# A change to a kernel

A Trainium2 kernel in Tile. Each change is traced through the code before it is run; then its result is given, and at the end why.

## The inputs

From the reference program:

~~~python
D_MODEL = 1024
BATCH = 1
SEQ = 2048
DEPTH = 2
CHUNK = 64
QBLK = 128
HEAD_DIM = 64
NORM_EPS = 1e-6
A_HEADS = 4
A_QK_WIDTH = A_HEADS * 2 * HEAD_DIM
A_VDIM = 2 * HEAD_DIM
A_WIDTH = A_HEADS * A_VDIM
B_HEADS = 8
B_WIDTH = B_HEADS * HEAD_DIM
C_HEADS = 8
C_KV_HEADS = 2
C_GROUP = C_HEADS // C_KV_HEADS
C_WIDTH = C_HEADS * HEAD_DIM
C_KV_WIDTH = C_KV_HEADS * HEAD_DIM
WINDOW = 128
WIN_CHUNKS = WINDOW // CHUNK
D_HEADS = 8
D_WIDTH = D_HEADS * HEAD_DIM
D_LEFT_CHUNKS = 8
D_BAND = (D_LEFT_CHUNKS + 1) * CHUNK
REL_MAX = 256
REL_SIZE = REL_MAX + CHUNK
EVEN_SPLITS = (A_QK_WIDTH, A_QK_WIDTH, A_WIDTH, A_WIDTH, B_WIDTH, B_WIDTH, B_WIDTH, B_WIDTH, B_HEADS)
ODD_SPLITS = (C_WIDTH, C_KV_WIDTH, C_KV_WIDTH, C_WIDTH, D_WIDTH, D_WIDTH, D_WIDTH, D_WIDTH)
P_EVEN = sum(EVEN_SPLITS)
P_ODD = sum(ODD_SPLITS)
MIX_EVEN = A_WIDTH + B_WIDTH
MIX_ODD = C_WIDTH + D_WIDTH
kernel_name = "hybrid_chunk_causal_attn_trunk"
_drawn_inputs = setup_inputs
def setup_inputs(seed: int = 0) -> dict:
    key = jax.random.key(seed)
    ne = (DEPTH + 1) // 2
    no = DEPTH // 2
    ks = jax.random.split(key, 23)
    def nrm(k, shape, s):
        return s * jax.random.normal(k, shape, jnp.float32)
    def gain(k, shape):
        return 1.0 + 0.1 * jax.random.normal(k, shape, jnp.float32)
    return {
        "x": jax.random.normal(ks[0], (BATCH, SEQ, D_MODEL), jnp.float32),
        "even_ln_g": gain(ks[1], (ne, D_MODEL)),
        "even_w_in": nrm(ks[2], (ne, D_MODEL, P_EVEN), D_MODEL ** -0.5),
        "even_w_out": nrm(ks[3], (ne, MIX_EVEN, D_MODEL), MIX_EVEN ** -0.5),
        "a_q_norm_g": gain(ks[4], (ne, HEAD_DIM)),
        "a_k_norm_g": gain(ks[5], (ne, HEAD_DIM)),
        "a_lambda_q1": nrm(ks[6], (ne, HEAD_DIM), 0.1),
        "a_lambda_k1": nrm(ks[7], (ne, HEAD_DIM), 0.1),
        "a_lambda_q2": nrm(ks[8], (ne, HEAD_DIM), 0.1),
        "a_lambda_k2": nrm(ks[9], (ne, HEAD_DIM), 0.1),
        "a_subln_g": gain(ks[10], (ne, A_VDIM)),
        "b_q_norm_g": gain(ks[11], (ne, HEAD_DIM)),
        "b_k_norm_g": gain(ks[12], (ne, HEAD_DIM)),
        "b_forget_bias": 3.0 + nrm(ks[13], (ne, B_HEADS), 0.5),
        "odd_ln_g": gain(ks[14], (no, D_MODEL)),
        "odd_w_in": nrm(ks[15], (no, D_MODEL, P_ODD), D_MODEL ** -0.5),
        "odd_w_out": nrm(ks[16], (no, MIX_ODD, D_MODEL), MIX_ODD ** -0.5),
        "c_q_norm_g": gain(ks[17], (no, HEAD_DIM)),
        "c_k_norm_g": gain(ks[18], (no, HEAD_DIM)),
        "c_sinks": nrm(ks[19], (no, C_HEADS), 0.5),
        "d_q_norm_g": gain(ks[20], (no, HEAD_DIM)),
        "d_k_norm_g": gain(ks[21], (no, HEAD_DIM)),
        "d_rel_bias": nrm(ks[22], (no, D_HEADS, REL_SIZE), 0.5),
    }
def setup_inputs(seed=0):
    import zlib
    import numpy as np
    out = dict(_drawn_inputs(seed))
    spreads = {}
    factors = {'a_lambda_q1': 6.566,
     'a_lambda_k2': 8.0,
     'b_q_norm_g': 5.909,
     'b_k_norm_g': 6.595,
     'odd_ln_g': 2.875,
     'c_q_norm_g': 6.991,
     'c_k_norm_g': 6.98,
     'c_sinks': 8.0,
     'd_q_norm_g': 8.0,
     'd_k_norm_g': 8.0,
     'd_rel_bias': 3.949}
    for name, (base, spread) in spreads.items():
        noise = np.random.default_rng([zlib.crc32(name.encode()), seed]).standard_normal(out[name].shape)
        drawn = base * np.exp(spread * noise) if base else spread * noise
        out[name] = jnp.asarray(drawn.astype(out[name].dtype))
    for name, factor in factors.items():
        out[name] = (out[name] * factor).astype(out[name].dtype)
    return out
~~~

## The kernel

This version passes the check below. Parts that the changes do not touch are left out, as marked.

~~~python
import math
from contextlib import ExitStack
import concourse.bass as bass
import concourse.tile as tile
from concourse import mybir
from concourse._compat import with_exitstack
from concourse.masks import make_identity
F32 = mybir.dt.float32
F32R = mybir.dt.float32r
F16 = mybir.dt.float16
BF16 = mybir.dt.bfloat16
I32 = mybir.dt.int32
AF = mybir.ActivationFunctionType
ALU = mybir.AluOpType
AX = mybir.AxisListType
P = 128
SEQ = 2048
DM = 1024
NT = SEQ // P
KB = DM // P
EPS = 1e-6
# ... lines 22 to 27 stand in the diff
        self.st, self.x, self.p, self.q, self.v, self.ahead = st, x, p, q, v, ahead
    def t(self):
        def run():
            for g in [self.st[k] for k in ("fink", "fin") if k in self.st]:
                for _ in g:
                    pass
        return [(0.4, run)]
def merge(streams):
    order = []
    for si, (lo, hi, pieces) in enumerate(streams):
        total = sum(c for c, _ in pieces) or 1.0
        at = 0.0
        for pi, (c, f) in enumerate(pieces):
            order.append((lo + (hi - lo) * (at + 0.5 * c) / total, si, pi, f))
            at += c
    for _, _, _, f in sorted(order, key=lambda o: o[:3]):
        f()
class Trunk:
    def __init__(self, ctx, tc, t):
        self.ctx, self.tc, self.nc, self.t = ctx, tc, tc.nc, t
# ... lines 48 to 59 stand in the diff
        self.pT = pool("pT", 2, space=bass.MemoryType.PSUM)
        self.pO = pool("pO", 1, space=bass.MemoryType.PSUM)
        self.idf = self.const.tile([P, P], F32, name="idf")
        one = self.const.tile([P, 1], F32, name="one")
        nc.vector.memset(one[:], 1.0)
        nc.scalar.activation(one[:], one[:], AF.Exp)
# ... lines 66 to 72 stand in the diff
            nc.sync.dma_start(g[:], t[f"ln{i}"])
# ... lines 74 to 84 stand in the diff
    def split(self, hi, lo, src, hi_eng, lo_eng):
        nc = self.nc
        if hi_eng is nc.scalar:
            nc.scalar.activation(hi, src, AF.Copy)
        else:
# ... lines 90 to 105 stand in the diff
        g = self.const.tile([P, 64], F32, name=name)
# ... lines 107 to 185 stand in the diff
        n = nq + nk
        sq = ap.tile([P, n, 64], F32, tag="sq", name="sq", bufs=1)
        nc.scalar.activation(sq[:].rearrange("p h d -> p (h d)"), z[:, :n * 64], AF.Square)
        ssq = self.sm.tile([P, n], F32, tag="ssq", name="ssq")
        nc.vector.tensor_reduce(out=ssq[:], in_=sq[:], axis=AX.X, op=ALU.add)
# ... lines 191 to 199 left out
        hl = ap.tile([P, n, 2, 64], F32R, tag="hl", name="hl", bufs=2)
        self.split(hl[:, :, 0], hl[:, :, 1], zn, nc.vector, nc.gpsimd)
        yield
        pt = self.pT.tile([P, n, P], F32R, tag="t", name="ptq")
# ... lines 204 to 207 left out
        if nk:
            nc.scalar.activation(kdst, p32[:, nq:], AF.Copy)
        if nq:
            qT = ap.tile([P, 2, nq, P], F32R, tag="qT", name="qT", bufs=2)
            nc.scalar.activation(qT[:, 0], p32[:, :nq], AF.Copy)
# ... lines 213 to 225 stand in the diff
            for kb in range(KB):
# ... lines 227 to 237 stand in the diff
    def v_split(self, z, inv, heads):
        nc = self.nc
        nc.vector.tensor_tensor(out=z, in0=z, in1=inv[:], op=ALU.mult)
        V = self.kvp.tile([P, heads, 2, P // heads], F16, tag="V", name="V", bufs=19)
        self.split(V[:, :, 0], V[:, :, 1], z.rearrange("p (h d) -> p h d", h=heads), nc.scalar, nc.gpsimd)
        return V
    def weights_T(self, w, n, scale=PSC):
        nc, ap = self.nc, self.ap
        hl = ap.tile([P, 2048], F16, tag="ph", name="ph", bufs=3)
        nc.scalar.activation(hl[:, :n], w, AF.Copy, scale=scale)
        nc.vector.scalar_tensor_tensor(out=hl[:, n:2 * n], in0=w, scalar=scale, in1=hl[:, :n], op0=ALU.mult, op1=ALU.subtract)
        pt = ap.tile([P, 16, P], F16, tag="pt", name="pT", bufs=PTB)
        nc.sync.dma_start_transpose(out=pt[:, :2 * n // P], in_=hl[:, :2 * n])
        return pt[:, :2 * n // P].rearrange("p (a b) q -> p a b q", a=2)
# ... lines 252 to 258 stand in the diff
            o = g[:] if len(mul.shape) == 2 else g[:].rearrange("p (h d) -> p h d", h=mul.shape[1])
            nc.gpsimd.tensor_tensor(out=o, in0=o, in1=mul, op=ALU.mult)
        return g
    def qk_row(self, row_st, q, ks, slot, kb0, m, bias, scale, last=None):
# ... lines 263 to 272 left out
        def piece(i, b, n):
            if i == 0:
                state["mx"] = self.sm.tile([P, 8], F32, tag="mx", name="mx")
            if (b - kb0) // 8 >= len(row_st["rows"]):
                row_st["rows"].append((self.ap.tile([P, 1024], F32, tag="row", name="row", bufs=6), min(8, kb0 + m - b)))
            row = row_st["rows"][-1][0]
            c0 = (b - kb0) % 8 * P if kb0 == 0 else (b - kb0) * P
            ps = self.pS.tile([P, 512], F32, tag="s", name="pss")
# ... lines 281 to 284 left out
            for off, nn, bt in bias(b, n):
                c = state["ci"]
                nc.vector.tensor_tensor_reduce(
                    out=row[:, c0 + off:c0 + off + nn], in0=ps[:, off:off + nn], in1=bt, op0=ALU.add, op1=ALU.min,
                    scale=-scale, scalar=state["prev"], accum_out=state["mx"][:, c:c + 1])
# ... lines 290 to 301 left out
        rows = row_st["rows"]
        for i, (row, hm) in enumerate(rows):
# ... lines 304 to 306 left out
    def two_sums(self, st, own=True):
# ... lines 308 to 313 left out
    def heads_av(self, nh, items, r, gate, dst):
        nc, ap = self.nc, self.ap
        st = {}
        def mm(own):
            if "O" not in st:
                st["O"] = self.pO.tile([P, nh, P], F32, tag="o", name="OT")
            O = st["O"]
# ... lines 321 to 324 left out
        def end():
            O = st["O"]
            o = ap.tile([P, nh, 64], F32, tag="oT", name="oT", bufs=2)
# ... lines 328 to 337 left out
        pieces.append((0.0, end))
        return pieces
    def ktile(self, ks, tb):
# ... lines 341 to 347 stand in the diff
        def mk(tb):
            st = {}
            m = tb + 1
            def p():
                def z():
                    if "z" not in st:
                        st["z"] = self.pz.tile([P, 512], F32, tag="z", name="z")
# ... lines 355 to 366 stand in the diff
                        self.forget_gate(st, tb)
                    next(g)
                    vs.append(self.v_split(z[:, 256:384], u["inv"], 1))
                    st["gate"] = self.silu2(z[:, 384:512], self.subg[:])
# ... lines 371 to 373 left out
            def bias(b, n):
# ... lines 375 to 406 left out
            def v():
                def mm(j, n):
                    if j == 0:
                        st["O"] = self.pO.tile([P, 2, P], F32, tag="o", name="OA")
                    O = st["O"]
# ... lines 412 to 416 left out
                def end():
                    O, gate = st["O"], st["gate"]
                    sq = ap.tile([P, P], F32, tag="oT", name="oT", bufs=2)
# ... lines 420 to 424 left out
                    nc.vector.tensor_tensor(out=o[:], in0=o[:], in1=u["sc"][:], op=ALU.mult)
                    nc.scalar.activation(sq[:], o[:], AF.Square, accum_out=ss[:])
                    y = self.rstd(ss[:], 1, P, "x")
                    nc.vector.scalar_tensor_tensor(out=o[:], in0=o[:], scalar=y[:, 0:1], in1=gate[:], op0=ALU.mult, op1=ALU.mult)
                    nc.sync.dma_start(self.mix[0][tb][:, h * P:h * P + P], o[:])
                pieces = [(0.178 * min(4, m - j), lambda j=j: mm(j, min(4, m - j))) for j in range(0, m, 4)]
                pieces.append((0.0, end))
# ... lines 432 to 438 stand in the diff
        bias_t = {}
        def prep(tb):
            if kind == "B":
                if tb % 4 == 0:
                    for h in range(2):
                        b = bias_t[tb // 4, h] = self.bp.tile([P, 512], F32, tag="bias", name="biasB", bufs=9)
# ... lines 445 to 448 left out
        def mk(tb):
# ... lines 450 to 452 left out
            def p():
                def z():
                    if "z" not in st:
                        st["z"] = self.pz.tile([P, 512], F32, tag="z", name="z")
# ... lines 457 to 466 stand in the diff
                    vs.append(self.v_split(z[:, 256:384], us["inv"], 2))
                    st["gate"] = self.silu2(z[:, 384:512], us["sc"][:])
# ... lines 469 to 472 left out
            def bias(h, b, n):
# ... lines 474 to 503 left out
    def relbias(self, h):
        nc = self.nc
        f = self.ap.tile([P, 640], F32, tag="row", name="flip", bufs=6)
        src = self.t["d_rel"][h:h + 1, 0:640]
        nc.sync.dma_start(f[:], bass.AP(tensor=src.tensor, offset=src.offset, ap=[[1, P], [1, 640]]))
        b = self.bp.tile([P, 640], F32, tag="biasD", name=f"biasD{h}", bufs=4)
        for i in range(2):
            ps = self.pS.tile([P, 512], F32, tag="s", name="psb")
            nc.tensor.matmul(ps[:, :320], self.anti[:], f[:, 320 * i:320 * i + 320], start=True, stop=True)
            nc.vector.tensor_copy(b[:, 320 * i:320 * i + 320], ps[:, :320])
# ... lines 514 to 520 stand in the diff
            st = {}
# ... lines 522 to 525 left out
            def p():
# ... lines 527 to 529 left out
                    return st[k]
# ... lines 531 to 537 stand in the diff
                        vs.append(self.v_split(z2[:, 128:256], us["inv"], 2))
                        next(g)
# ... lines 540 to 550 stand in the diff
                    next(g)
                    st["fin"] = g
                return pieces + self.proj(st, lambda: zf("z")[:], W, 512) + [(0.45, post)]
            def q():
                def piece(g2):
                    if g2 == 0:
                        st["row"] = ap.tile([P, 4, w], F32, tag="row", name="rowC", bufs=6)
                        st["st"] = self.sm.tile([P, 4, 3], F32, tag="stC", name="stC", bufs=3)
                    row, sst = st["row"], st["st"]
                    ps = self.pS.tile([P, 2, w], F32, tag="s", name="psC")
# ... lines 561 to 570 left out
                    for i in range(2):
                        g = 2 * g2 + i
                        hh = 4 * kv + g
                        nc.vector.tensor_tensor_reduce(
                            out=row[:, g], in0=ps[:, i], in1=self.biasC[:, off:off + w], op0=ALU.add, op1=ALU.min,
                            scale=-float(2.0 ** (-8.0 * (hh + 1) / 8)),
# ... lines 577 to 584 left out
            def v():
                def wt(g, j):
                    return lambda: st["T"][:, :, g * m + j]
                return self.heads_av(
                    4, [(g, wt(g, j), lambda j=j: vs[kb0 + j][:, kv], j == 0, j == m - 1) for g in range(4) for j in range(m)],
# ... lines 590 to 610 stand in the diff
                    res = st["res"] = self.ap.tile([P, DM], F32, tag="row", name="res", bufs=6)
                    nc.sync.dma_start(res[:], self.t["x"][tb * P:tb * P + P, :] if layer == 0 else self.x1[tb][:])
                pieces.append((0.0, load))
                for n in range(2):
                    def z(n=n):
                        if n not in st:
                            st[n] = self.pz.tile([P, 512], F32, tag="z", name="zo")
                        return st[n][:]
# ... lines 619 to 625 stand in the diff
                return pieces
            return Step(st, x, p)
        return [mk(tb) for tb in range(NT)]
    def forget(self, st):
# ... lines 630 to 637 stand in the diff
        g = self.sm.tile([16, P], F32, tag="fg", name="fg", bufs=1)
        nc.vector.tensor_reduce(out=g[:], in_=ps[0:16, 0:256].rearrange("p (a t) -> p t a", a=2), axis=AX.X, op=ALU.add)
# ... lines 640 to 646 stand in the diff
        nc.vector.scalar_tensor_tensor(out=a[:], in0=y[:], scalar=-1.0, in1=y[:], op0=ALU.mult, op1=ALU.max)
        nc.scalar.activation(a[:], a[:], AF.Exp, scale=-1.0)
        nc.scalar.activation(a[:], a[:], AF.Ln, bias=1.0)
        nc.vector.scalar_tensor_tensor(out=a[:], in0=y[:], scalar=0.0, in1=a[:], op0=ALU.min, op1=ALU.subtract)
# ... lines 651 to 655 left out
        c = self.bp.tile([8, 512], F32, tag="bias", name="fc", bufs=9)
# ... lines 657 to 660 left out
    def forget_constants(self):
        nc, t, c = self.nc, self.t, self.const
        self.ones8 = c.tile([8, 1], F32, name="ones8")
        nc.vector.memset(self.ones8[:], 1.0)
# ... lines 665 to 671 stand in the diff
        nc, t, c = self.nc, self.t, self.const
        v = self.vec = self.ap.tile([P, 912], F32, tag="row", name="vec", bufs=6)
        nc.sync.dma_start(v[:], t["vec"].broadcast_to([P, 912]))
# ... lines 675 to 677 left out
        self.bf = c.tile([P, 8], F32, name="bf")
# ... lines 679 to 700 left out
        it = self.ap.tile([P, 512], I32, tag="row", name="iot", bufs=6)
        f = self.ap.tile([P, 512], F32, tag="row", name="iof", bufs=6)
# ... lines 703 to 709 left out
    def drive(self, steps, events):
        N = len(steps)
        D, XD, TD = 2, 4, 1
        wp, wt, wq, wv = (0, 1), (0, .2), (0, .9), (.4, 1)
# ... lines 714 to 758 left out
        at = 0.0
        for i in range(-XD, N + 1):
# ... lines 761 to 767 left out
            merge([(*wp, paced(timed(get(i + D, "p"), *wp, at, w), slack)), (*wt, get(i + TD, "t")),
                   (*wq, marked(timed(get(i, "q"), *wq, at, w))), (*wv, marked(timed(get(i - 1, "v"), *wv, at, w)))])
            at += w
# ... lines 771 to 784 stand in the diff
        units = []
        def after(anchor, f):
            n = len(nc.cur_bb.bb.instructions)
            f()
            info = mybir.DependencyInfo(mybir.DependencyClass.Sync, mybir.DependencyReason.SCHED_ONLY)
            for i in nc.cur_bb.bb.instructions[n:]:
# ... lines 791 to 854 stand in the diff
        def dist0():
            self.distA = self.bp.tile([P, SEQ - P], F16, name="distA")
            self.diagA = self.bp.tile([P, 4 * P], F32, name="diagA")
            self.ndist(self.diagA[:], 3 * P, self.distA[:], SEQ - P)
            nc.vector.memset(self.diagA[0:64, 4 * P - 64:], NEG)
# ... lines 860 to 871 stand in the diff
            self.bp = stack.enter_context(tc.tile_pool(name="b1", bufs=1))
            self.biasC = self.bp.tile([P, 256], F32, name="biasC")
# ... lines 874 to 889 left out
def lay_out(inputs):
# ... lines 891 to 895 left out
    we, wo = f["even_w_in"][0], f["odd_w_in"][0]
    xT = np.ascontiguousarray(f["x"][0].reshape(NT, P, KB, P).transpose(0, 3, 2, 1).reshape(NT, P, KB * P))
    gains = lambda g: np.ascontiguousarray(g[0].reshape(KB, P).T)
    w0 = [slab(we, sum((r(g * 512 + h * 128, 128) for g in range(4)), [])) for h in range(4)]
    w0 += [slab(we, sum((r(2048 + g * 512 + j * 128, 128) for g in range(4)), [])) for j in range(4)]
    wf = np.ascontiguousarray(we[:, 4096:4104].reshape(KB, P, 8).transpose(1, 0, 2))
    wc = [slab(wo, r(kv * 256, 256) + r(768 + kv * 256, 256)) for kv in range(2)]
    wckv = slab(wo, r(512, 256))
    wd = [slab(wo, sum((r(1280 + g * 512 + j * 128, 128) for g in range(4)), [])) for j in range(4)]
# ... lines 905 to 913 left out
def kernel(**inputs):
# ... lines 915 to 921 left out
    for name, a in lay_out(inputs).items():
        a = _np.ascontiguousarray(a)
        arrays[f"in_{name}_dram"] = a
        args.append(nc.dram_tensor(f"in_{name}_dram", a.shape, _mybir.dt.from_np(a.dtype), kind="ExternalInput").ap())
    args.append(nc.dram_tensor("out_0_dram", (SEQ, DM), F32, kind="ExternalOutput").ap())
# ... lines 927 to 930 left out
~~~

## The check

Each version is built for the chip and then run in the instruction-level simulator with its race detector on. The run must end, and the outputs must be finite and agree with the reference within bounds. A version can fail by a data race, a semaphore race, a deadlock, NaN or inf, wrong values, a read of memory that it has not written, or a refusal by the build. The simulator fills memory that was never written with NaN and refuses most reads of bytes that still belong to an earlier tile. Tile gives a tile its slot at its first write; tiles of one tag take their slots in the order in which the code first writes them, while other ready work may be reordered; a deadlock over slots is found when the kernel is built. The race detector takes semaphore waits and drains, with what follows from them, as order. Queue order serves between TensorE's matmuls and transposes, except in the row-tile case below; on another engine it does not order a compute instruction's write after an earlier compute instruction's read, whatever the distance. It also counts as data races, when nothing orders them, two engines on one PSUM bank and 32-partition quadrant, reads included; two matmuls from different row tiles of one tiling mode into one bank and quadrant; and two Pool instructions in which different Q7 cores both read or both write the same 16 partitions, the cores being counted from each operand's start partition. A wait on an engine's compute instruction covers its earlier compute instructions. Most reads of SBUF or PSUM bytes last written under another tensor's name are refused, padding included.

## Change 1, to the kernel above

~~~diff
--- before.py
+++ after.py
@@ -22,6 +22,7 @@
 NEG = -1e30
 SCRATCH = 1024
 PTB = 6
+RES = frozenset([0, 1] + list(range(2, NT - 2, 2)))
 PSC = 2.0 ** 15
 class Step:
     def __init__(self, st, x, p, q=None, v=None, ahead=9):
@@ -48,12 +49,13 @@
         nc = self.nc
         pool = lambda name, bufs, **k: ctx.enter_context(tc.tile_pool(name=name, bufs=bufs, **k))
         self.const = pool("const", 1)
-        self.wp = pool("wp", 22)
+        self.wp = pool("wp", 11)
         self.xp = pool("xp", 4)
         self.kvp = pool("kvp", 1)
         self.ap = pool("ap", 1)
         self.sm = pool("sm", 6)
         self.vsc = pool("vsc", 2)
+        self.wsc = pool("wsc", 8)
         self.dram = pool("dram", 1, space=bass.MemoryType.DRAM)
         self.pz = pool("pz", 2, space=bass.MemoryType.PSUM)
         self.pS = pool("pS", 3, space=bass.MemoryType.PSUM)
@@ -66,7 +68,6 @@
         make_identity(nc, self.idf[:])
         self.idr = self.const.tile([P, P], F32R, name="idr")
         nc.vector.tensor_copy(self.idr[:], self.idf[:])
-        self.rs = [self.const.tile([P, NT], F32, name=f"rs{i}") for i in range(2)]
         self.lng = []
         for i in range(2):
             g = self.const.tile([P, KB], F32, name=f"lng{i}")
@@ -74,11 +75,14 @@
             self.lng.append(g)
         self.ones = self.const.tile([P, P], BF16, name="ones")
         nc.vector.memset(self.ones[:], 1.0)
+        self.onesf = self.const.tile([P, P], F32, name="onesf")
+        nc.vector.memset(self.onesf[:], 1.0)
         self.mhalf = self.const.tile([P, 8], F32, name="mhalf")
         nc.vector.memset(self.mhalf[:], -0.5)
         def dt_(n, s):
             return [self.dram.tile(s, F32, name=f"{n}{b}") for b in range(NT)]
-        self.xs = [[self.dram.tile([P, 2 * KB * P], F32, name=f"xs{i}_{b}") for b in range(NT)] for i in range(2)]
+        self.xs = [[self.dram.tile([P, 2 * KB * P], F16, name=f"xs{i}_{b}") for b in range(NT)] for i in range(2)]
+        self.xT = [[None] * NT for _ in range(2)]
         self.mix = [dt_("mixa", [P, DM]), dt_("mixb", [P, DM])]
         self.x1 = dt_("x1_", [P, DM])
         self.cumd = [self.dram.tile([8, 512], F32, name=f"cumd{i}") for i in range(4)]
@@ -90,16 +94,16 @@
             hi_eng.tensor_copy(hi, src)
         h = hi.bitcast(F32) if hi.dtype == F32R else hi
         lo_eng.tensor_tensor(out=lo, in0=src, in1=h, op=ALU.subtract)
-    def rstd(self, ssq, n, count, tag, out=None):
+    def rstd(self, ssq, n, count, tag, scale=1.0):
         nc = self.nc
         v = self.sm.tile([P, n], F32, tag=f"v{tag}", name="v")
-        nc.gpsimd.tensor_scalar(out=v[:], in0=ssq, scalar1=1.0 / count, scalar2=EPS, op0=ALU.mult, op1=ALU.add)
+        nc.gpsimd.tensor_scalar(out=v[:], in0=ssq, scalar1=scale ** -2 / count, scalar2=EPS * scale ** -2, op0=ALU.mult, op1=ALU.add)
         y = self.sm.tile([P, n], F32, tag=f"y{tag}", name="y")
         nc.gpsimd.tensor_tensor(out=y[:], in0=v[:], in1=self.mhalf[:, :n], op=ALU.pow)
         q = self.sm.tile([P, n], F32, tag=f"q{tag}", name="q")
         nc.vector.tensor_tensor(out=q[:], in0=y[:], in1=y[:], op=ALU.mult)
         nc.vector.scalar_tensor_tensor(out=q[:], in0=q[:], scalar=-0.5, in1=v[:], op0=ALU.mult, op1=ALU.mult)
-        nc.vector.scalar_tensor_tensor(out=y[:] if out is None else out, in0=q[:], scalar=1.5, in1=y[:], op0=ALU.add, op1=ALU.mult)
+        nc.vector.scalar_tensor_tensor(out=y[:], in0=q[:], scalar=1.5, in1=y[:], op0=ALU.add, op1=ALU.mult)
         return y
     def qk_gain(self, i, name, scale=0.125):
         v = self.vec
@@ -107,79 +111,88 @@
         self.nc.vector.scalar_tensor_tensor(out=g[:], in0=v[:, 128 * i:128 * i + 64], scalar=scale, in1=v[:, 128 * i + 64:128 * i + 128],
                                             op0=ALU.mult, op1=ALU.mult)
         return g
-    def load_w(self, src, n=512, ktag=False, lo_eng=None, gain=None, first=False):
+    def load_w(self, src, gain, n=512, ktag=False, lo_eng=None, raw=None):
         nc = self.nc
         if ktag and n == 512:
-            w = self.kvp.tile([P, 2, 512], F32R, tag="K", name="wk", bufs=5)
-            hi, lo = w[:, 0, :n], w[:, 1, :n]
+            w = self.kvp.tile([P, 2, 512], F16, tag="K", name="wk", bufs=5)
+        elif ktag:
+            w = self.bp.tile([P, 2, 256], F16, tag="wkv", name="wkv", bufs=4)
         elif n == 256:
-            if ktag:
-                w = self.bp.tile([P, 2, 256], F32R, tag="wkv", name="wkv", bufs=4)
+            w = self.wp.tile([P, 2, 256], F16, tag="w", name="wkv")
+        else:
+            w = self.wp.tile([P, 2, 512], F16, tag="w", name="w")
+        hi, lo = w[:, 0], w[:, 1]
+        if raw is None:
+            raw = self.wp.tile([P, 512], F32, tag="wraw", name="wraw", bufs=2)[:, :n]
+            nc.sync.dma_start(raw, src)
+        if lo_eng is nc.vector:
+            nc.scalar.activation(hi, raw, AF.Copy, scale=gain)
+            nc.vector.scalar_tensor_tensor(out=lo, in0=raw, scalar=gain, in1=hi, op0=ALU.mult, op1=ALU.subtract)
+            return hi, lo
+        nc.gpsimd.tensor_scalar(out=raw, in0=raw, scalar1=gain, scalar2=1.0, op0=ALU.mult, op1=ALU.mult)
+        self.split(hi, lo, raw, nc.scalar, nc.gpsimd)
+        return hi, lo
+    def w_squares(self, ssq, raw, gain, junk):
+        self.nc.scalar.activation(junk, raw, AF.Square, scale=1.0 if gain is None else gain, accum_out=ssq)
+    def w_scale(self, ssq, gain):
+        nc = self.nc
+        n = ssq.shape[1]
+        ps = self.pT.tile([P, 8], F32, tag="t", name="psn")
+        nc.tensor.matmul(ps[:, :n], self.onesf[:], ssq, start=True, stop=True)
+        t = self.sm.tile([P, 4], F32, tag="wt", name="wt", bufs=2)
+        nc.vector.tensor_reduce(out=t[:, 0:1], in_=ps[:, :n], axis=AX.X, op=ALU.add)
+        sc = self.wsc.tile([P, 2], F32, tag="sc", name="sc")
+        gs = self.wsc.tile([P, KB], F32, tag="gs", name="gs")
+        self.powers(t[:, 1:2], t[:, 0:1], ((t[:, 2:3], -1, 204), (sc[:, 0:1], 1, 40), (sc[:, 1:2], -1, 214)))
+        if gain is None:
+            nc.vector.tensor_copy(gs[:], t[:, 2:3].broadcast_to([P, KB]))
+        else:
+            nc.vector.tensor_scalar(out=gs[:], in0=gain, scalar1=t[:, 2:3], scalar2=None, op0=ALU.mult)
+        return gs, sc
+    def powers(self, h, ssq, outs):
+        nc = self.nc
+        h = h.bitcast(I32)
+        nc.vector.tensor_scalar(out=h, in0=ssq.bitcast(I32), scalar1=24, scalar2=None, op0=ALU.logical_shift_right)
+        for o, m, b in outs:
+            o = o.bitcast(I32)
+            nc.vector.tensor_scalar(out=o, in0=h, scalar1=m, scalar2=b, op0=ALU.mult, op1=ALU.add)
+            nc.vector.tensor_scalar(out=o, in0=o, scalar1=23, scalar2=None, op0=ALU.logical_shift_left)
+    def norm_x(self, layer, tbs, rows):
+        nc, ap = self.nc, self.ap
+        n = len(rows)
+        ssq = self.sm.tile([P, n], F32, tag="xss", name="xss")
+        hls = [ap.tile([P, 2, DM], F16, tag="ph", name="xhl", bufs=3) for _ in rows]
+        for i, x in enumerate(rows):
+            nc.scalar.activation(hls[i][:, 0].bitcast(BF16), x, AF.Square, accum_out=ssq[:, i:i + 1])
+        r = self.rstd(ssq[:], n, DM, "x", scale=2.0 ** 10)
+        for i, (tb, x, hl) in enumerate(zip(tbs, rows, hls)):
+            nc.scalar.activation(hl[:, 0], x, AF.Copy, scale=r[:, i:i + 1])
+            nc.vector.scalar_tensor_tensor(out=hl[:, 1], in0=x, scalar=r[:, i:i + 1], in1=hl[:, 0], op0=ALU.mult, op1=ALU.subtract)
+            if tb in RES:
+                xt = self.xT[layer][tb] = self.xp.tile([P, 2 * KB, P], F16, tag="xr", name="xr", bufs=len(RES))
             else:
-                w = self.wp.tile([P, 2, 256], F32R, tag="w", name="wkv")
-            hi, lo = w[:, 0], w[:, 1]
-        else:
-            hi = self.wp.tile([P, 512], F32R, tag="w", name="wh")[:, :n]
-            lo = self.wp.tile([P, 512], F32R, tag="w", name="wl")[:, :n]
-        if first:
-            raw = self.bp.tile([P, 512], F32, tag="bias", name="wraw", bufs=9)[:, :n]
-        else:
-            raw = self.wp.tile([P, 512], F32, tag="wraw", name="wraw", bufs=2)[:, :n]
-        nc.sync.dma_start(raw, src)
-        if gain is not None and lo_eng is nc.vector:
-            nc.scalar.activation(hi, raw, AF.Copy, scale=gain)
-            nc.vector.scalar_tensor_tensor(out=lo, in0=raw, scalar=gain, in1=hi.bitcast(F32), op0=ALU.mult, op1=ALU.subtract)
-            return hi, lo
-        if gain is not None:
-            nc.gpsimd.tensor_scalar(out=raw, in0=raw, scalar1=gain, scalar2=1.0, op0=ALU.mult, op1=ALU.mult)
-        self.split(hi, lo, raw, nc.scalar, lo_eng or nc.gpsimd)
-        return hi, lo
-    def row_scale(self, blocks, junk, out):
-        nc = self.nc
-        n = len(blocks)
-        ssq = self.sm.tile([P, n, 2], F32, tag="xss", name="xss")
-        for i, xs in enumerate(blocks):
-            for half, x in enumerate(xs):
-                nc.scalar.activation(x if junk is None else junk, x, AF.Square, accum_out=ssq[:, i, half:half + 1])
-        nc.vector.tensor_tensor(out=ssq[:, :, 0], in0=ssq[:, :, 0], in1=ssq[:, :, 1], op=ALU.add)
-        self.rstd(ssq[:, :, 0], n, DM, "x", out)
-    def transposed(self, xs, dst):
-        nc = self.nc
-        for half, x in enumerate(xs):
-            ps = self.pT.tile([P, 4, P], F32, tag="t", name="psx")
-            for i in range(4):
-                nc.tensor.transpose(ps[:, i], x[:, P * i:P * i + P], self.idf[:])
-            xt = self.ap.tile([P, 4, 2, P], F32R, tag="pt", name="xnT", bufs=PTB)
-            self.split(xt[:, :, 0], xt[:, :, 1], ps[:], nc.scalar, nc.vector)
-            nc.sync.dma_start(dst[:, 1024 * half:1024 * half + 1024], xt[:].bitcast(F32).rearrange("p k a t -> p (k a t)"))
-    def x_tiles(self):
-        xs = [self.xp.tile([P, KB // 2, 2, P], F32R, tag="x", name="x") for _ in range(2)]
-        return [(x[:, :, 0], x[:, :, 1], x) for x in xs]
-    def load_x(self, st, src):
-        st["x"] = self.x_tiles()
-        for i, (_, _, x) in enumerate(st["x"]):
-            self.nc.sync.dma_start(x[:].bitcast(F32).rearrange("p k a t -> p (k a t)"), src[:, 1024 * i:1024 * i + 1024])
-    def split_x(self, st, src, dst, lo_eng):
-        nc = self.nc
-        st["x"] = self.x_tiles()
-        for i, (h, l, x) in enumerate(st["x"]):
-            raw = self.ap.tile([P, KB // 2, P], F32, tag="ph", name="xraw", bufs=3)
-            nc.sync.dma_start(raw[:].rearrange("p k t -> p (k t)"), src[:, 512 * i:512 * i + 512])
-            self.split(h, l, raw[:], nc.vector, lo_eng)
-            nc.sync.dma_start(dst[:, 1024 * i:1024 * i + 1024], x[:].bitcast(F32).rearrange("p k a t -> p (k a t)"))
+                xt = ap.tile([P, 2 * KB, P], F16, tag="pt", name="xt", bufs=PTB)
+            nc.sync.dma_start_transpose(out=xt[:], in_=hl[:].rearrange("p a k -> p (a k)"))
+            if tb not in RES:
+                nc.sync.dma_start(self.xs[layer][tb][:], xt[:].rearrange("p k t -> p (k t)"))
+    def load_x(self, st, layer, tb):
+        x = self.xT[layer][tb]
+        if tb not in RES:
+            x = self.xp.tile([P, 2 * KB, P], F16, tag="x", name="x", bufs=2)
+            self.nc.sync.dma_start(x[:].rearrange("p k t -> p (k t)"), self.xs[layer][tb][:])
+        st["x"] = x
     def proj(self, st, ps, w, n):
         nc = self.nc
         def piece(kb):
-            xh, xl, _ = st["x"][2 * kb // KB]
-            i = kb % (KB // 2)
+            xh, xl = st["x"][:, kb], st["x"][:, KB + kb]
             wh, wl = w[kb]
-            nc.tensor.matmul(ps(), xh[:, i, :], wh, start=(kb == 0), stop=False)
-            nc.tensor.matmul(ps(), xh[:, i, :], wl, start=False, stop=False)
-            nc.tensor.matmul(ps(), xl[:, i, :], wh, start=False, stop=(kb == KB - 1))
+            nc.tensor.matmul(ps(), xh, wh, start=(kb == 0), stop=False)
+            nc.tensor.matmul(ps(), xh, wl, start=False, stop=False)
+            nc.tensor.matmul(ps(), xl, wh, start=False, stop=(kb == KB - 1))
         return [(3 * n * 0.42e-3, lambda kb=kb: piece(kb)) for kb in range(KB)]
-    def evac(self, z, n, layer, tb):
+    def evac(self, z, n, sc):
         zs = self.ap.tile([P, 512], F32, tag="zs", name="zs", bufs=3)
-        self.nc.scalar.activation(zs[:, :n], z[:, :n], AF.Copy, scale=self.rs[layer][:, tb:tb + 1])
+        self.nc.scalar.activation(zs[:, :n], z[:, :n], AF.Copy, scale=sc[:, 0:1])
         return zs
     def qk_prep(self, st, z, nq, nk, gain, kdst, mul=None):
         nc, ap = self.nc, self.ap
@@ -213,13 +226,13 @@
             nc.scalar.activation(qT[0:64, 1], p32[64:128, :nq], AF.Copy)
             nc.scalar.activation(qT[64:128, 1], p32[0:64, :nq], AF.Copy)
             st["q"] = [qT[:, :, s] for s in range(nq)]
-    def v_scale(self, W, c, bias):
+    def v_scale(self, W, wsc, c, adj):
         nc = self.nc
         sq = []
         def square(kb):
             if not sq:
                 sq.append(self.ap.tile([P, KB, P], BF16, tag="ph", name="wsq", bufs=3))
-            w = W[kb][0][:, c:c + P].bitcast(F32)
+            w = W[kb][0][:, c:c + P]
             nc.gpsimd.tensor_tensor(out=sq[0][:, kb], in0=w, in1=w, op=ALU.mult)
         def sums():
             ps = self.pT.tile([P, P], F32, tag="t", name="psw")
@@ -227,11 +240,10 @@
                 nc.tensor.matmul(ps[:], self.ones[:], sq[0][:, kb], start=(kb == 0), stop=(kb == KB - 1))
             t = self.ap.tile([P, P], F32, tag="oT", name="vss", bufs=2)
             nc.vector.tensor_copy(t[:], ps[:])
-            h = self.ap.tile([P, P], I32, tag="oT", name="vsh", bufs=2)
-            nc.vector.tensor_scalar(out=h[:], in0=t[:].bitcast(I32), scalar1=24, scalar2=None, op0=ALU.logical_shift_right)
-            for e, m, b in ((inv, -1, 199), (sc, 1, bias - 72)):
-                nc.vector.tensor_scalar(out=e[:].bitcast(I32), in0=h[:], scalar1=m, scalar2=b, op0=ALU.mult, op1=ALU.add)
-                nc.vector.tensor_scalar(out=e[:].bitcast(I32), in0=e[:].bitcast(I32), scalar1=23, scalar2=None, op0=ALU.logical_shift_left)
+            h = self.ap.tile([P, P], F32, tag="oT", name="vsh", bufs=2)
+            self.powers(h[:], t[:], ((inv[:], -1, 189), (sc[:], 1, 65 + adj)))
+            nc.vector.tensor_scalar(out=inv[:], in0=inv[:], scalar1=wsc()[:, 1:2], scalar2=None, op0=ALU.mult)
+            nc.vector.tensor_scalar(out=sc[:], in0=sc[:], scalar1=wsc()[:, 0:1], scalar2=None, op0=ALU.mult)
         inv = self.vsc.tile([P, P], F32, tag="vi", name="inv")
         sc = self.vsc.tile([P, P], F32, tag="vo", name="vsc")
         return inv, sc, [(0.0, lambda kb=kb: square(kb)) for kb in range(KB)], [(0.5, sums)]
@@ -252,7 +264,7 @@
     def silu2(self, z, mul=None):
         nc = self.nc
         n = z.shape[1]
-        g = self.ap.tile([P, n], F32, tag="gate", name="gate", bufs=8)
+        g = self.ap.tile([P, n], F32, tag="gate", name="gate", bufs=6)
         nc.scalar.activation(g[:], z, AF.Tanh, scale=0.5)
         nc.vector.scalar_tensor_tensor(out=g[:], in0=g[:], scalar=1.0, in1=z, op0=ALU.add, op1=ALU.mult)
         if mul is not None:
@@ -341,7 +353,7 @@
         if tb % 4 == 0:
             ks.append(self.kvp.tile([P, 2, 512], F32R, tag="K", name="kT", bufs=5))
         return ks[tb // 4][:, :, (tb % 4) * P:(tb % 4) * P + P]
-    def unit_A(self, h, W, X):
+    def unit_A(self, h, W, wsc, X):
         nc, ap = self.nc, self.ap
         slope = float(2.0 ** (-8.0 * (h + 1) / 4))
         ks, vs, u = [], [], {}
@@ -355,12 +367,12 @@
                     return st["z"][:]
                 pieces = self.proj(st, z, W, 512)
                 if tb == 0:
-                    u["inv"], u["sc"], a, b = self.v_scale(W, 256, 55 + 72)
+                    u["inv"], u["sc"], a, b = self.v_scale(W, wsc, 256, 0)
                     pieces = a + pieces + b
                 if h == 0:
                     pieces.append((KB * 0.107, lambda: self.forget(st)))
                 def post():
-                    z = self.evac(st["z"], 512, 0, tb)
+                    z = self.evac(st["z"], 512, wsc())
                     kd = self.ktile(ks, tb)
                     g = self.qk_prep(st, z, 2, 2, self.gA[h], kd)
                     if h == 0:
@@ -432,7 +444,7 @@
                 return pieces
             return Step(st, lambda: X(st, tb), p, q, v)
         return [mk(tb) for tb in range(NT)]
-    def unit_BD(self, kind, u, W, X):
+    def unit_BD(self, kind, u, W, wsc, X):
         nc, ap = self.nc, self.ap
         layer = 0 if kind == "B" else 1
         ks, vs, us = [], [], {}
@@ -457,10 +469,10 @@
                     return st["z"][:]
                 pieces = self.proj(st, z, W, 512)
                 if tb == 0:
-                    us["inv"], us["sc"], a, b = self.v_scale(W, 256, 55 + 72 - 16)
+                    us["inv"], us["sc"], a, b = self.v_scale(W, wsc, 256, -16)
                     pieces = a + pieces + b
                 def post():
-                    z = self.evac(st["z"], 512, layer, tb)
+                    z = self.evac(st["z"], 512, wsc())
                     kd = self.ktile(ks, tb)
                     g = self.qk_prep(st, z, 2, 2, self.gB if kind == "B" else self.gD, kd)
                     next(g)
@@ -514,7 +526,7 @@
         nc.vector.memset(b[0:64, 576:640], NEG)
         nc.vector.memset(b[64:128, 0:64], NEG)
         return b
-    def unit_C(self, kv, W, Wkv, KV, X):
+    def unit_C(self, kv, W, wsc, Wkv, wsckv, KV, X):
         nc, ap = self.nc, self.ap
         ks, vs, us = KV
         def mk(tb):
@@ -531,7 +543,7 @@
                 pieces = []
                 if Wkv is not None:
                     def post2():
-                        z2 = self.evac(st["zk"], 256, 1, tb)
+                        z2 = self.evac(st["zk"], 256, wsckv())
                         kd = self.ktile(ks, tb)
                         g = self.qk_prep(st, z2, 0, 2, self.gC, kd)
                         next(g)
@@ -540,11 +552,11 @@
                         st["fink"] = g
                     pieces = self.proj(st, lambda: zf("zk")[:, :256], Wkv, 256)
                     if tb == 0:
-                        us["inv"], us["sc"], a, b = self.v_scale(Wkv, 128, 55 + 72 - 16)
+                        us["inv"], us["sc"], a, b = self.v_scale(Wkv, wsckv, 128, -16)
                         pieces = a + pieces + b
                     pieces.append((0.11, post2))
                 def post():
-                    z = self.evac(st["z"], 512, 1, tb)
+                    z = self.evac(st["z"], 512, wsc())
                     g = self.qk_prep(st, z, 4, 0, self.gC, None, self.islope[:, 4 * kv:4 * kv + 4])
                     next(g)
                     st["gate"] = self.silu2(z[:, 256:512], us["sc"][:, None, 64 * kv:64 * kv + 64].broadcast_to([P, 4, 64]))
@@ -590,21 +602,26 @@
                     lambda: st["st"][:, :, 1], lambda: st["gate"], self.mix[1][tb][:, 256 * kv:256 * kv + 256])
             return Step(st, lambda: X(st, tb), p, q, v)
         return [mk(tb) for tb in range(NT)]
-    def out_proj(self, layer, W, hook, done):
+    def out_proj(self, layer, W, wsc, done):
         nc = self.nc
         def mk(tb):
             st = {}
             def x():
-                hook(tb)
-                st["x"] = self.x_tiles()
-                m = self.ap.tile([P, KB, P], F32, tag="row", name="mixr", bufs=6)
-                mf = m[:].rearrange("p k t -> p (k t)")
-                nc.sync.dma_start(mf, self.mix[layer][tb][:])
-                for half, (h, l, _) in enumerate(st["x"]):
-                    ps = self.pT.tile([P, 4, P], F32, tag="t", name="psm")
-                    for i in range(4):
-                        nc.tensor.transpose(ps[:, i], m[:, 4 * half + i], self.idf[:])
-                    self.split(h, l, ps[:], nc.scalar, nc.vector)
+                ap = self.ap
+                m = ap.tile([P, DM], F32, tag="row", name="mixr", bufs=6)
+                nc.sync.dma_start(m[:], self.mix[layer][tb][:])
+                t = self.sm.tile([P, 6], F32, tag="mt", name="mt")
+                hl = ap.tile([P, 2, DM], F16, tag="ph", name="mhl", bufs=3)
+                nc.scalar.activation(hl[:, 0].bitcast(BF16), m[:], AF.Square, accum_out=t[:, 0:1])
+                inv = t[:, 2:3]
+                self.powers(t[:, 1:2], t[:, 0:1], ((inv, -1, 204), (t[:, 3:4], 1, 60)))
+                st["sc"] = t[:, 4:6]
+                for i in range(2):
+                    nc.vector.tensor_tensor(out=t[:, 4 + i:5 + i], in0=wsc[i]()[:, 0:1], in1=t[:, 3:4], op=ALU.mult)
+                nc.scalar.activation(hl[:, 0], m[:], AF.Copy, scale=inv)
+                nc.vector.scalar_tensor_tensor(out=hl[:, 1], in0=m[:], scalar=inv, in1=hl[:, 0], op0=ALU.mult, op1=ALU.subtract)
+                xt = st["x"] = ap.tile([P, 2 * KB, P], F16, tag="pt", name="xm", bufs=PTB)
+                nc.sync.dma_start_transpose(out=xt[:], in_=hl[:].rearrange("p a k -> p (a k)"))
             def p():
                 pieces = []
                 def load():
@@ -619,7 +636,7 @@
                     def add(n=n):
                         o = st["res"]
                         s = slice(512 * n, 512 * n + 512)
-                        nc.vector.tensor_tensor(out=o[:, s], in0=st[n][:], in1=o[:, s], op=ALU.add)
+                        nc.vector.scalar_tensor_tensor(out=o[:, s], in0=st[n][:], scalar=st["sc"][:, n:n + 1], in1=o[:, s], op0=ALU.mult, op1=ALU.add)
                         if n == 1:
                             done(tb, o)
                     pieces += self.proj(st, z, W[n], 512) + [(0.0, add)]
@@ -630,8 +647,8 @@
         nc = self.nc
         ps = st["f"] = self.pT.tile([P, 512], F32, tag="t", name="psf")
         for kb in range(KB):
-            x = st["x"][2 * kb // KB][2][:, kb % (KB // 2)]
-            nc.tensor.matmul(ps[0:16, 0:256], self.wf[:, kb].rearrange("p a h -> p (a h)"), x.rearrange("p a t -> p (a t)"),
+            x = st["x"][:, kb::KB]
+            nc.tensor.matmul(ps[0:16, 0:256].rearrange("p (a t) -> p a t", a=2), self.wf[:, kb].rearrange("p a h -> p (a h)"), x,
                              start=(kb == 0), stop=(kb == KB - 1))
     def forget_gate(self, st, tb):
         nc, ps = self.nc, st["f"]
@@ -640,7 +657,7 @@
         nc.tensor.transpose(ps[:, 256:272], g[:], self.idf[0:16, 0:16])
         f = self.sm.tile([P, 8], F32, tag="ff", name="ff", bufs=2)
         nc.vector.tensor_reduce(out=f[:], in_=ps[:, 256:272].rearrange("p (a h) -> p h a", a=2), axis=AX.X, op=ALU.add)
-        nc.vector.scalar_tensor_tensor(out=self.fy[:, tb], in0=f[:], scalar=self.rs[0][:, tb:tb + 1], in1=self.bf[:], op0=ALU.mult, op1=ALU.add)
+        nc.vector.scalar_tensor_tensor(out=self.fy[:, tb], in0=f[:], scalar=self.wfsc[:, 0:1], in1=self.bf[:], op0=ALU.mult, op1=ALU.add)
     def log_gates(self):
         nc, y = self.nc, self.fy
         a = self.fa = self.bp.tile([P, NT, 8], F32, tag="bias", name="fa", bufs=9)
@@ -665,7 +682,13 @@
         w = self.bp.tile([P, KB, 8], F32, tag="bias", name="wfr", bufs=9)
         nc.sync.dma_start(w[:], t["wf"])
         nc.vector.tensor_tensor(out=w[:], in0=w[:], in1=self.lng[0][:].unsqueeze(2).broadcast_to([P, KB, 8]), op=ALU.mult)
-        self.wf = c.tile([P, KB, 2, 8], F32R, name="wf")
+        ssq = self.sm.tile([P, 1], F32, tag="wss", name="wfss", bufs=2)
+        junk = self.ap.tile([P, KB * 8], F32, tag="out", name="wfj", bufs=2)
+        wf = w[:].rearrange("p k h -> p (k h)")
+        self.w_squares(ssq[:], wf, None, junk[:])
+        gs, self.wfsc = self.w_scale(ssq[:], None)
+        nc.vector.tensor_scalar(out=wf, in0=wf, scalar1=gs[:, 0:1], scalar2=None, op0=ALU.mult)
+        self.wf = c.tile([P, KB, 2, 8], F16, name="wf")
         self.split(self.wf[:, :, 0], self.wf[:, :, 1], w[:], nc.vector, nc.vector)
         self.fy = c.tile([P, NT, 8], F32, name="fy")
     def constants(self):
@@ -771,14 +794,34 @@
     def run(self):
         nc, tc, t = self.nc, self.tc, self.t
         Ws = {}
-        def want(key, kb, ktag=False, lo_eng=None, first=False):
+        scales = {}
+        def parts(key, kb):
             name, i = key
-            lst = Ws.setdefault(key, [])
             src = t["wckv"][kb] if name == "wckv" else t[name][i, kb]
-            gain = None if name[:2] == "wo" else self.lng[name != "w0"][:, kb:kb + 1]
-            lst.append(self.load_w(src, 256 if name == "wckv" else 512, ktag, lo_eng, gain, first))
+            return src, 256 if name == "wckv" else 512
+        def gains(key):
+            return None if key[0][:2] == "wo" else self.lng[key[0] != "w0"]
+        def want(key, kb, ktag=False, lo_eng=None, raw=None):
+            src, n = parts(key, kb)
+            need(key).append(self.load_w(src, scales[key][0][:, kb:kb + 1], n, ktag, lo_eng, raw))
         def need(key):
             return Ws.setdefault(key, [])
+        def scale_of(key):
+            return lambda: scales[key][1]
+        def squares(key, kb, raw=None):
+            src, n = parts(key, kb)
+            if kb == 0:
+                scales[key] = self.sm.tile([P, KB], F32, tag="wss", name="wss", bufs=2)
+            g = gains(key)
+            junk = raw
+            if raw is None:
+                raw = junk = self.wp.tile([P, 512], F32, tag="wrn", name="wrn", bufs=1)[:, :n]
+                nc.sync.dma_start(raw, src)
+            else:
+                junk = self.ap.tile([P, 512], F32, tag="zs", name="junk", bufs=3)[:, :n]
+            self.w_squares(scales[key][:, kb:kb + 1], raw, None if g is None else g[:, kb:kb + 1], junk)
+            if kb == KB - 1:
+                scales[key] = self.w_scale(scales[key][:], None if g is None else g[:])
         events = {}
         def at(step, f):
             events.setdefault(step, []).append(f)
@@ -791,64 +834,68 @@
                 if "DMA" in type(i).__name__:
                     tc.add_manual_dep(i, anchor.name, info, reason="late")
         def norm0(tbs):
-            blocks = []
+            rows = []
             for tb in tbs:
-                xs = []
-                for half in range(2):
-                    x = self.bp.tile([P, 512], F32, tag="bias", name="x0", bufs=9)
-                    nc.sync.dma_start(x[:], t["x"][tb * P:tb * P + P, 512 * half:512 * half + 512])
-                    xs.append(x[:])
-                blocks.append(xs)
-            self.row_scale(blocks, None, self.rs[0][:, tbs[0]:tbs[-1] + 1])
-        def X0(st, tb):
-            self.split_x(st, t["xT"][tb], self.xs[0][tb], nc.vector if tb < 2 else nc.gpsimd)
-        X = [lambda st, tb, i=i: self.load_x(st, self.xs[i][tb]) for i in range(2)]
+                x = self.ap.tile([P, DM], F32, tag="row", name="x0", bufs=6)
+                nc.sync.dma_start(x[:], t["x"][tb * P:tb * P + P, :])
+                rows.append(x[:])
+            self.norm_x(0, tbs, rows)
+        X = [lambda st, tb, i=i: self.load_x(st, i, tb) for i in range(2)]
         def done0(tb, o):
             nc.sync.dma_start(self.x1[tb][:], o[:])
-            xs = [o[:, :512], o[:, 512:]]
-            junk = self.ap.tile([P, 512], F32, tag="zs", name="junk", bufs=3)
-            self.transposed(xs, self.xs[1][tb])
-            self.row_scale([xs], junk[:], self.rs[1][:, tb:tb + 1])
+            self.norm_x(1, (tb,), [o[:]])
         def done1(tb, o):
             nc.sync.dma_start(t["out"][tb * P:tb * P + P, :], o[:])
         steps = []
         for u in range(4):
-            steps += self.unit_A(u, need(("w0", u)), X[0] if u else X0)
+            steps += self.unit_A(u, need(("w0", u)), scale_of(("w0", u)), X[0])
         for u in range(4):
-            steps += self.unit_BD("B", u, need(("w0", 4 + u)), X[0])
+            steps += self.unit_BD("B", u, need(("w0", 4 + u)), scale_of(("w0", 4 + u)), X[0])
         gap = [Step({}, lambda: None, None) for _ in range(2)]
         steps += gap
         s_o0 = len(steps)
-        nohook = lambda tb: None
-        steps += self.out_proj(0, [need(("wo0", 0)), need(("wo0", 1))], nohook, done0)
+        steps += self.out_proj(0, [need(("wo0", 0)), need(("wo0", 1))], [scale_of(("wo0", i)) for i in range(2)], done0)
         s_c = len(steps)
         KV = ([], [], {})
-        steps += self.unit_C(0, need(("wc", 0)), need(("wckv", 0)), KV, X[1])
-        steps += self.unit_C(1, need(("wc", 1)), None, KV, X[1])
+        steps += self.unit_C(0, need(("wc", 0)), scale_of(("wc", 0)), need(("wckv", 0)), scale_of(("wckv", 0)), KV, X[1])
+        steps += self.unit_C(1, need(("wc", 1)), scale_of(("wc", 1)), None, None, KV, X[1])
         s_d = len(steps)
         for u in range(4):
-            steps += self.unit_BD("D", u, need(("wd", u)), X[1])
+            steps += self.unit_BD("D", u, need(("wd", u)), scale_of(("wd", u)), X[1])
         steps += gap
         s_o1 = len(steps)
-        steps += self.out_proj(1, [need(("wo1", 0)), need(("wo1", 1))], nohook, done1)
+        steps += self.out_proj(1, [need(("wo1", 0)), need(("wo1", 1))], [scale_of(("wo1", i)) for i in range(2)], done1)
         def loads(first, key, start, every=1, ktag=(), lo_eng=None):
             for kb in range(KB):
                 at(first + start + kb * every, lambda kb=kb: want(key, kb, kb in ktag, lo_eng))
         at(20, self.log_gates)
         for i in range(4):
             at(22 + i, lambda i=i: self.cumulate(i))
-        for tbs, step in zip(((0,), (1,), (2, 3), (4, 5, 6, 7), (8, 9, 10, 11), (12, 13, 14, 15)), (1, 1, 2, 4, 8, 11)):
+        for tbs, step in [((1,), 0)] + [((i, i + 1), i) for i in range(2, NT, 2)]:
             at(step, lambda tbs=tbs: norm0(tbs))
+        def norms(first, key):
+            for kb in range(KB):
+                at(first + kb, lambda kb=kb: squares(key, kb))
         for u in range(1, 8):
+            norms(1 if u == 1 else 16 * (u - 1) - 5, ("w0", u))
             loads(16 * (u - 1), ("w0", u), 10 if u == 1 else 4)
+        norms(16 * 7 - 5, ("wo0", 0))
+        norms(16 * 7 + 5, ("wo0", 1))
         loads(16 * 7, ("wo0", 0), 4)
         loads(s_o0 + 1, ("wo0", 1), 0, 0, ktag=(3, 4, 5, 6, 7))
+        norms(s_o0 + 1, ("wckv", 0))
+        norms(s_o0 + 2, ("wc", 0))
         loads(s_c - 1, ("wckv", 0), 1, 0, ktag=(0, 1, 2, 3), lo_eng=nc.vector)
         loads(s_c - 1, ("wc", 0), 1, 0, lo_eng=nc.vector)
+        norms(s_c - 5, ("wc", 1))
         loads(s_c, ("wc", 1), 4)
+        norms(s_c + 11, ("wd", 0))
         loads(s_c + 16, ("wd", 0), 4)
         for u in range(1, 4):
+            norms(s_d + 16 * (u - 1) - 5, ("wd", u))
             loads(s_d + 16 * (u - 1), ("wd", u), 4)
+        norms(s_d + 43, ("wo1", 0))
+        norms(s_d + 53, ("wo1", 1))
         loads(s_d + 48, ("wo1", 0), 4)
         loads(s_o1 + 1, ("wo1", 1), 0, 0, ktag=(3, 4, 5, 6, 7))
         stack = ExitStack()
@@ -860,12 +907,17 @@
         def open0():
             self.bp = stack.enter_context(tc.tile_pool(name="b0", bufs=1))
             dist0()
+            norm0((0,))
+            raws = []
             for kb in range(KB):
-                want(("w0", 0), kb, lo_eng=nc.vector, first=kb > 1)
-                if kb == 2:
-                    self.anchor = nc.cur_bb.bb.instructions[-1]
-                if kb == 0:
-                    steps[0].x()
+                raw = self.bp.tile([P, 512], F32, tag="bias", name="wraw", bufs=9)
+                nc.sync.dma_start(raw[:], parts(("w0", 0), kb)[0])
+                raws.append(raw)
+                squares(("w0", 0), kb, raw[:])
+            self.anchor = nc.cur_bb.bb.instructions[-1]
+            for kb in range(KB):
+                want(("w0", 0), kb, lo_eng=nc.vector, raw=raws[kb][:])
+            steps[0].x()
             self.forget_constants()
         def open1():
             stack.close()
~~~

### Trace

1. Hunks in order, with no judgement.
   - `RES` is added: {0, 1, 2, 4, 6, 8, 10, 12}, 8 members.
   - Pools: `wp` goes from 22 to 11 buffers and `wsc` (8) is added.
   - `rs` is removed. `onesf` is added. DRAM `xs` becomes F16. `xT` holds Python references.
   - `rstd` gains `scale` and loses `out`.
   - `load_w`: hi and lo of one weight block become one F16 tile. Tags are `K`, `wkv`, `w` and `wraw`.
   - New `w_squares`, `w_scale` (PSUM tag `t`, tags `wt`, `sc`, `gs`), `powers` and `norm_x` (tags `xss`, `ph`, `xr`, `pt`). `load_x` uses tag `x`, 2 slots.
   - `proj` indexes a [P, 16, P] F16 tile. `evac` takes a weight scale.
   - `v_scale` multiplies by weight scales. `gate` goes from 8 to 6 slots.
   - `unit_A`, `unit_BD` and `unit_C` receive scale lambdas.
   - `out_proj` transposes by DMA and scales in `add`.
   - `forget`, `forget_gate` and `forget_constants` use F16 and `wfsc`.
   - `run`: `squares`, `norms`, a new schedule and a new `open0`.

2. Constants and `rstd`. The factor `scale ** -2` on the mean and on EPS gives y = 2^10 times the reciprocal root. `norm_x` therefore makes F16 values near 1024 for unit-size inputs, and an outlier of 5 gives about 5120, below F16's maximum of 65504. `w_scale` returns `sc[:, 0:1]` from `h + 40`, against `-h + 204` for the weight gain. The exponents sum to 244 = 2·127 − 10, which cancels the 2^10. `out_proj` uses 204 and 60, which sum to 264 = 254 + 10, and this restores the 2^10 taken off in `sc`. Values close.

3. `v_scale`. Its squares are now of scaled F16 weights. `inv` has offset 189 and `sc` has offset 65 + adj, sum 254 + adj. The factors `wsc()[:, 1:2]` (−h + 214) and `[:, 0:1]` (h + 40) sum to 254. The product of the two scales is 2^adj, as in the old form (199 + bias − 72 = 254 + adj with bias 127 + adj). This closes.

4. Operand legality. `powers` writes int32 through bitcast views of fp32 SBUF tiles, with the operations of the old `v_scale`. `w_scale` reads PSUM `ps` with VectorE as its one tensor input. The matmul takes fp32 `onesf` and fp32 `ssq`, both in SBUF, and all n columns are written before the reduce (n = 8, or 1 for wf). `x = st["x"][:, kb::KB]` gives [P, 2, P], 256 moving columns, which is under the 512 limit. The transposes are issued from sync, with 2-byte data into SBUF, as the Trainium skill's DMA page requires in its table of X-bar constraints.

5. Who writes each scale before it is read? For `("w0", 1)`, `norms` runs at events 1 to 8 and `loads` at 10 to 17. For u = 2, norms run at 11 to 18 and loads at 20 to 27. For wo0/0, norms run at 107 to 114 and loads from 116. For wo0/1, norms run at 117 to 124 and loads at `s_o0 + 1` = 131. For wckv, norms end at `s_o0 + 8`, wc/0 ends at `s_o0 + 9`, and both load at `s_c` = `s_o0 + 16`. For wc/1, norms end at `s_c + 2` and loads start at `s_c + 4`. `wss` has 2 slots and at most two keys overlap. Closes.

6. x tiles. `xr` has 8 slots for 8 resident blocks. Layer 1 refills each slot after layer 0's last reader in unit B. Blocks 14 and 15 are adjacent and non-resident, which fits the 2 `x` slots. Whether events at a step run before that step's `x()` is in left-out lines 761-767, and the order for `norm0((2, 3))` at event 2 rests on it. That cannot be settled here.

7. Space. `w`: 22·2048 = 45056 becomes 11·2048 = 22528, plus `wrn` 2048. `x`: 16384 becomes 8192 + 32768. `gate`: −2048. The sum is about +2 KiB, with about 1 KiB more from `onesf` and `wsc`, while `wkv` in b1 falls 4 KiB. The total cannot be formed from the printed lines, and the growth is small.

8. Slots of tag `w`. Formerly a 512-wide block took two slots (`wh` and `wl`) out of 22, and a 256-wide non-ktag block took one (`wkv`). Now each takes one of 11. For 512-wide blocks 22/2 = 11, so their capacity is unchanged. For a plain unit there are 8 live and 3 ahead. For out_proj 0, wo0/0 takes 8 and wo0/1 takes kb 0, 1, 2 (kb 3 to 7 go to `K`), so 8 + 3 = 11 fits exactly. Out_proj 1 is the same.

9. Question: does unit C still fit? `loads(s_c - 1, ("wckv", 0), 1, 0, ktag=(0, 1, 2, 3), ...)` sends kb 0 to 3 to `self.bp.tile(... tag="wkv", bufs=4)`. Blocks kb 4 to 7 reach `elif n == 256: w = self.wp.tile([P, 2, 256], F16, tag="w", ...)`, which is 4 slots. `loads(s_c - 1, ("wc", 0), 1, 0, ...)` has no ktag, so all 8 blocks take tag `w`. The need is 4 + 8 = 12 and the pool has 11. The old count was 4 + 16 = 20 of 22, which fitted.

10. Can one of the first eleven be freed early? The Wkv blocks are read by `self.proj(st, lambda: zf("zk")[:, :256], Wkv, 256)` for every tb of `unit_C(0, ...)`, so to tb = 15. The wc/0 blocks kb 0 to 6 are read by `self.proj(st, lambda: zf("z")[:], W, 512)`, also to tb = 15. First writes go in code order: wckv 4, 5, 6, 7, then wc/0 kb 0 to 6, even once every wo0 tile is released. The eleven slots are then full, and wc/0 kb 7 waits for a release.

11. Do the releases need kb 7? The tb = 0 accumulation in z runs kb 0 to 7, and its last piece has `stop=(kb == KB - 1)` and reads `w[7]`. Until then `post` cannot evacuate z, so its PSUM tile stays held. The PSUM pools printed are 2 + 3 + 2 + 1 = 8 tiles of a bank, all of PSUM, so z tiles for 16 steps cannot coexist. Step 15's z is never first-written, so wc/0 kb 0 to 6 are never released. The exact pool of `zk` is in left-out lines 527-529. Even if the zk products could run ahead, they share these few PSUM tiles in code order with the stuck z tiles. With pool `pz`, z(0) sticks, zk(1) sticks with it, since the `zs` tile of its evacuation comes after that of z(0) in code order, and z(1) has no slot. So wckv 4 to 7 are not released either. The wait is a cycle: kb 7 waits for a slot, the slot waits for later projections, and those wait for z(0), which waits for kb 7.

12. Remaining places. `sc` has 8 slots with at most a handful of scales live around `s_c` (wo0/0, wo0/1, wckv, wc/0, wc/1). `mt` has 6 slots for tiles held from `x()` to `add`, about 3 steps. `junk` in tag `zs` is short-lived. `anchor` now comes at the end of the first `w_scale` of `open0`, before the later traced DMAs. None of these adds a cycle.

13. Weighing. The `w` shortage at unit C is arithmetic (12 wanted, 11 present, none releasable) and does not depend on the schedule. It is met when the scheduler builds the kernel, before any simulation. The event order in step 6 is only an open point. The forecast is a deadlock over slots of tag `w`, found at the build.

Verdict before the run: it deadlocks (chance of passing: 5 in 100).

### Result

The version deadlocked.

~~~text
DeadlockException: Deadlock detected!
Tile x_23587 (needed by I-23588, InstDMACopy from kernel.py::182) is waiting for a slot of tag 'x' (without tag= or offset=, a tile's tag is its name) of pool 'xp' (bufs=2); all of that tag's slots are held by x_22989, x_23252.
Tile z_23052 (needed by I-23053, InstMatmult from kernel.py::189) is waiting for a slot of tag 'z' (without tag= or offset=, a tile's tag is its name) of pool 'pz' (bufs=2); all of that tag's slots are held by z_22941, z_22991.
Tile w_22692 (needed by I-22695, InstActivation from kernel.py::129) is waiting for a slot of tag 'w' (without tag= or offset=, a tile's tag is its name) of pool 'wp' (bufs=11); all of that tag's slots are held by w_22657, w_22662, w_22667, w_22672, w_22677, w_22682, w_22687, wkv_22637, wkv_22642, wkv_22647, wkv_22652.
Tile wraw_23247 (needed by I-23248, InstDMACopy from kernel.py::127) is waiting for a slot of tag 'wraw' (without tag= or offset=, a tile's tag is its name) of pool 'wp' (bufs=2); all of that tag's slots are held by wraw_22693, wraw_23101.
Tile wrn_28674 (needed by I-28675, InstDMACopy from kernel.py::819) is waiting for a slot of tag 'wrn' (without tag= or offset=, a tile's tag is its name) of pool 'wp' (bufs=1); all of that tag's slots are held by wrn_28545.
Tile wss_28544 (needed by I-28547, InstActivation from kernel.py::136) is waiting for a slot of tag 'wss' (without tag= or offset=, a tile's tag is its name) of pool 'sm' (bufs=2); all of that tag's slots are held by wss_24280, wss_26560.
If the tiles on a line above must be live at the same time, raise bufs= for their tag or give some of them another tag.
  line 979, in kernel: with _tile.TileContext(nc, schedule_with_timeline_sim=True) as tc:
~~~

## Trying a fix

Steps 9 to 11 found this fault. `w_22692` is wc/0 kb 7; the 11 slots of tag `w` hold seven `w` tiles and `wkv_22637` to `wkv_22652`, and `z_23052` waits behind z(0). Halving `wp` left unit C one slot short; `wkv`, halved in bytes, can take all eight wckv blocks.

~~~diff
--- before.py
+++ after.py
@@ -117,5 +117,5 @@
             w = self.kvp.tile([P, 2, 512], F16, tag="K", name="wk", bufs=5)
         elif ktag:
-            w = self.bp.tile([P, 2, 256], F16, tag="wkv", name="wkv", bufs=4)
+            w = self.bp.tile([P, 2, 256], F16, tag="wkv", name="wkv", bufs=8)
         elif n == 256:
             w = self.wp.tile([P, 2, 256], F16, tag="w", name="wkv")
@@ -886,5 +886,5 @@
         norms(s_o0 + 1, ("wckv", 0))
         norms(s_o0 + 2, ("wc", 0))
-        loads(s_c - 1, ("wckv", 0), 1, 0, ktag=(0, 1, 2, 3), lo_eng=nc.vector)
+        loads(s_c - 1, ("wckv", 0), 1, 0, ktag=range(KB), lo_eng=nc.vector)
         loads(s_c - 1, ("wc", 0), 1, 0, lo_eng=nc.vector)
         norms(s_c - 5, ("wc", 1))
~~~

Eight wckv blocks fill eight `wkv` slots, and wc/0 takes 8 of 11 `w` slots, leaving 3 for wc/1, as in a plain unit. Tag `wkv` returns to 8192 bytes per partition, its size before the change, so pool `b1` does not grow over the passing version. The other pools are about 3 KiB larger, which the build may refuse. Numerics and races after the deadlock are still untested and are the larger risk. Chance of passing: 77 in 100.

The patched version passed the check.

The build, race and value checks pass, so the slot shortage is cured, with all eight wckv blocks kept; the patched version was not run on a chip. The two hunks were tested only together. The patch gives up the 4096 bytes that tag `wkv` had saved, and leaves the branch `elif n == 256:` without a user. `pool("wp", 12)` would also supply the missing slot, for 2048 bytes more in `wp`; that was not tried.

## Why change 1 failed

The deciding rule comes from the check's terms: tiles of one tag are first written in code order, and each needs a free slot. Before the change tag `w` had 22 slots and unit C's first pass took 4 + 16 = 20, so both weight sets could be live together. A 256-wide block already took a single slot, so its share did not shrink when the pool was halved.

On a chip. The build stops while the instructions are being ordered, so no program exists and nothing reaches a chip.

The trace in hindsight. The forecast was right, and steps 9 to 11 decided it. Step 6 slips in one place: `RES` ends at 12, so blocks 13, 14 and 15 are three non-resident blocks in a row, and its count of two does not show that 2 `x` slots are enough. The forecast does not rest on this.

Step 6 left the event order open, on left-out lines. Step 11 left the pool of `zk` open, and the message's `z` names do not settle it. Step 12's "about 3 steps" for `mt` rests on the left-out lines of `drive`. The space total of step 7 was never formed. The patched version carries the same events and the same `mt` and `x` buffers, and it builds and passes.

To carry over. When a change repacks tiles so that each takes one slot and halves `bufs`, recount the slots for every user of the tag: a tile that already took a single slot (here `wkv`) does not shrink with the others, and the count must cover all tiles live through a whole unit.
